# A change to a kernel

A Trainium2 kernel in raw Bass. Each change is traced through the code before it is run; then its result is given, and at the end why.

## The inputs

From the reference program:

~~~python
D_MODEL = 1024
BATCH = 1
SEQ = 512
DEPTH = 2
HEAD_DIM = 64
GROUP_HEADS = 4
GROUP_WIDTH = GROUP_HEADS * HEAD_DIM
N_GROUPS = 4
MIX_WIDTH = N_GROUPS * GROUP_WIDTH
BLOCK = 128
NEG_INF = -1e30
FOX_H = GROUP_HEADS
FOX_BIAS_INIT = 3.0
MLA_H = GROUP_HEADS
MLA_Q_RANK = D_MODEL // 4
MLA_KV_RANK = D_MODEL // 8
MLA_NOPE = HEAD_DIM
MLA_ROPE = HEAD_DIM // 2
MLA_V = HEAD_DIM
ROPE_THETA = 10000.0
SB_H = GROUP_HEADS
SWA_H = GROUP_HEADS
SWA_KV_H = 2
WINDOW = 128
D_FF = ((8 * D_MODEL + 767) // 768) * 256
ALPHA = (2.0 * DEPTH) ** 0.25
BETA = (8.0 * DEPTH) ** -0.25
SPLIT_SIZES = (
    FOX_H * HEAD_DIM, FOX_H * HEAD_DIM, FOX_H * HEAD_DIM, FOX_H,
    MLA_Q_RANK, MLA_KV_RANK, MLA_ROPE,
    SB_H * HEAD_DIM, SB_H * HEAD_DIM, SB_H * HEAD_DIM,
    SWA_H * HEAD_DIM, SWA_KV_H * HEAD_DIM, SWA_KV_H * HEAD_DIM,
)
IN_WIDTH = sum(SPLIT_SIZES)
MIX_WIDTH_2 = D_MODEL
DA_WIDTH = MIX_WIDTH_2 // 2
SC_WIDTH = MIX_WIDTH_2 // 4
DA_HEAD_DIM = 64
Q_BLOCK = 128
def setup_inputs(seed=0):
    out = dict(first_inputs(seed))
    for name, value in second_inputs(seed + 1).items():
        if name != "x":
            out[name + "_2"] = value
    return out
def setup_inputs(seed=0):
    import zlib
    import numpy as np
    out = dict(_drawn_inputs(seed))
    spreads = {}
    factors = {'fox_b_f': 26.392,
     'mla_g_q': 8.0,
     'mla_g_kv': 4.183,
     'swa_sinks': 3.68,
     'mix_g': 2.832,
     'ffn1_norm_2': 4.28,
     'lam_k1_2': 5.857,
     'lam_k2_2': 8.0,
     'subln_gain_2': 20.45,
     'lru_conv_b_2': 13.626,
     'lru_ba_2': 170.939,
     'lru_bx_2': 64.0,
     'ffn2_norm_2': 6.345,
     'final_norm_2': 21.102,
     'mix_norm_2': 3.077,
     'lru_wa_2': 3.109}
    for name, (base, spread) in spreads.items():
        noise = np.random.default_rng([zlib.crc32(name.encode()), seed]).standard_normal(out[name].shape)
        drawn = base * np.exp(spread * noise) if base else spread * noise
        out[name] = __import__('jax').numpy.asarray(drawn.astype(out[name].dtype))
    for name, factor in factors.items():
        out[name] = (out[name] * factor).astype(out[name].dtype)
    return out
~~~

## The kernel

This version passes the check below. Parts that the changes do not touch are left out, as marked.

~~~python
from contextlib import ExitStack, contextmanager
import math
import numpy as np
import concourse.bass as bass
from concourse import mybir
F32 = mybir.dt.float32
F32R = mybir.dt.float32r
ALU = mybir.AluOpType
ACT = mybir.ActivationFunctionType
AX = mybir.AxisListType
P = 128
D = 1024
S = 512
DEPTH = 2
HD = 64
DC = D // P
TT = S // P
# ... lines 18 to 31 left out
C1 = dict(mix_g=0, ln1_g=8, ln1_b=16, ln2_g=24, ln2_b=32, g_q=40, g_kv=42, b_f=43, sink=44)
# ... lines 33 to 38 left out
GROUPS = ("fox", "mla", "stick", "swa")
# ... lines 40 to 51 left out
PAIRS = dict(fox=((0, 1), (2, 3)), mla=((0, 1), (2, 3)), stick=((0, 1), (2, 3)), swa=((0, 2), (1, 3)))
TURN_LAG = 2
HEAD = (("w", 0), ("x", 0), ("x", 1), ("w", 1), ("x", 2), ("x", 3), ("w", 2), ("x", 4), ("x", 5), ("w", 3), ("x", 6), ("x", 7))
HEAD_LAG = 2
STREAM = [(tag, p, i) for tag in GROUPS for p in range(2) for i in range(TT)]
GROUP_ITEMS = 2 * TT
FILLERS = ((("sq", 0), 0, 3), (("sk", 0), 3, 6), (("sq", 1), 6, 8), (("sk", 1), 8, 10), (("sv", 0), 10, 12),
           (("sv", 1), 12, 14), (("sv", 2), 14, 16), (("sv", 3), 16, 18), ("wk", 18, 20), (("wq", 0), 20, 22),
           (("wq", 1), 22, 25))
LAST_STICK = 3 * GROUP_ITEMS - 1
EARLY_ROWS = 2
OPEN_OUTS = 3
ROWS_STEP = 27
APPLY_STEP = 28
OUTS_IN_STREAM = 3
OUT_CHUNK = dict(fox=0, mla=2, stick=4, swa=6)
DIFF_ITEMS = [(h, i) for h in range(4) for i in range(TT)]
DIFF_LAG = 2
# ... lines 70 to 74 left out
def diff_filler_chunks(n):
    for key, begin, end in DIFF_FILLERS:
        if begin <= n < end:
            at = [DC * k // (end - begin) for k in range(end - begin + 1)]
            return key, range(at[n - begin], at[n - begin + 1])
    return None, ()
def diff_filler_ended(n):
    return next((key for key, _, end in DIFF_FILLERS if end == n), None)
def head_ending_at(n):
    return DIFF_ITEMS[n][0] if 0 <= n < len(DIFF_ITEMS) and DIFF_ITEMS[n][1] == TT - 1 else None
def item_at(n):
    return STREAM[n] if 0 <= n < len(STREAM) else None
def pair_ending_at(n):
    item = item_at(n)
    return item[:2] if item and item[2] == TT - 1 else None
def first_block(tag, i):
    return max(i - 1, 0) if tag == "swa" else 0
def turned_at(i):
    return i * (i + 1) // 2
def filler_chunks(n):
    for key, begin, end in FILLERS:
        if begin <= n < end:
            at = [DC * k // (end - begin) for k in range(end - begin + 1)]
            return key, range(at[n - begin], at[n - begin + 1])
    return None, ()
def filler_ended(n):
    return next((key for key, _, end in FILLERS if end == n), None)
def group_at(n, behind):
    g, at = divmod(n - GROUP_ITEMS - behind, GROUP_ITEMS)
    return GROUPS[g] if at == 0 and 0 <= g < len(GROUPS) - 1 else None
def t5_parts(bank):
    out = []
    for m in range(8):
        lo, hi = max(m * T5W, bank * S), min((m + 1) * T5W, (bank + 1) * S)
        if lo < hi:
            out.append((m, lo - bank * S, slice(lo - m * T5W, hi - m * T5W)))
# ... lines 111 to 137 left out
class Signal:
# ... lines 139 to 148 left out
        for key in mine:
# ... lines 150 to 157 left out
        if self.here(key) in known:
            return self.here(key)
        return key if key in known else next(k for k in ((layer, DEPTH - 1, key) for layer in LAYERS) if k in known)
    def done(self, key, n=1):
        key = self.here(key)
        assert key not in self.events, (self.name, key)
        self.total += n
        self.events[key] = [self.total, {}]
        self.open[-1].append(key)
        self.counts.found[self.name] = self.events
        return self.sem, n
    def number(self, key, rounds=None):
        known = self.counts.known
        return self.count(self.find(key), rounds) if known else 1
    def count(self, found, rounds=None):
        value, loops = self.counts.known[self.name][found]
        here = {name: i for name, _, i in self.counts.loops}
# ... lines 175 to 177 left out
    def after(self, key, rounds=None):
        return self.sem, self.number(key, rounds)
    def before(self, key):
# ... lines 181 to 186 left out
    def slot(self, key, depth):
        if not self.counts.known:
            return 0
        value, loops = self.counts.known[self.name][self.find(key)]
        assert all(each % depth == 0 for each, _ in loops.values()), (self.name, key, loops)
        return (value - self.credit - 1) % depth
def build(nc, t, known):
    counts = Counts(known)
    loop = counts.loop
    with ExitStack() as ctx:
        def sb(name, shape, dt=F32):
            return ctx.enter_context(nc.sbuf_tensor(name, shape, dt))
        def overlay(*entries):
            with ExitStack() as scope:
                return [scope.enter_context(nc.sbuf_tensor(*entry)) for entry in entries]
# ... lines 202 to 214 left out
        ones = sb("ones", [P, P])
        zero = sb("zero", [P, 2])
        par1 = sb("par1", [P, N1])
        par2 = sb("par2", [P, N2 + 2])
        small = sb("small", [P, 128])
# ... lines 220 to 223 left out
        shift_weights, _, ln_sum, ln_squares, ln_square = overlay(
            ("shift_weights", [P, P], F32R), ("ahead_of_sums", [P, S - P], F32), ("ln_sum", [P, S], F32), ("ln_squares", [P, S], F32),
            ("ln_square", [P, 2, S], F32))
        _, shift_source = overlay(("ahead_of_squares", [P, 2 * S], F32), ("shift_source", [P, S], F32R))
        tails, = overlay(("tails", [P, 4, S], F32))
        _, t5_lo = overlay(("factor_kept", [P, S], F32), ("t5_lo", [P, 8, 256], F32R))
# ... lines 230 to 241 left out
        _, probs, probs_t = overlay(("kept_through_attention", [P, 30, S], F32), ("probs", [P, 8, S], F32),
# ... lines 243 to 248 left out
        _, da_k, mix_hi_late, da_v, _, sc_c, factor_squared, lru_x, lru_g, xr, gate_r, _, _, mix_lo_heads = overlay(
# ... lines 250 to 258 left out
        bucket_of, rel, rel_far, rel_rows, rel_hi, rel_lo, bucket_r, _, t5_row = overlay(
# ... lines 260 to 265 left out
        bank_s = [ctx.enter_context(nc.psum_tensor(f"bank_s{i}", [P, S], F32)) for i in range(4)]
        stat_bank = bank_s[3]
        out_in_scores = bank_s[1]
        def first_place(c, s):
            return ln_square[:, c % 2, HALVES[(c // 2) % 2 if s else 0]]
        def factor_banks(s):
            return bank_s[1 + s], bank_s[0 if s else 3]
        running_sum, running_squares = bank_s[2], bank_s[3]
        def latent_rows_bank(n):
            return bank_s[2 + n]
        def final_column(tile):
            return (bank_s[3], bank_s[3], bank_s[1], bank_s[2])[tile][:, tile % 2:tile % 2 + 1]
        def final_factor(s):
            return bank_s[3 if s else 0][:, HALVES[0]]
        def mix_row_bank(g):
            return bank_s[0] if g == 2 else bank_s[3]
# ... lines 282 to 302 left out
        s_read = signal("s_read", 4)
# ... lines 304 to 308 left out
        act_step = signal("act_step")
# ... lines 310 to 313 left out
        value = signal("value")
        centered = signal("centered")
        scaled = signal("scaled")
        factor_ready = signal("factor_ready")
        row_max = signal("row_max")
        probs_ready = signal("probs_ready")
        added = signal("added")
        product = signal("product")
        dve_step = signal("dve_step")
        def row_bank(h):
            return bank_s[s_read.slot(("diff", 3, TT - 1, h % 2), 4)]
        def early_end_bank(c):
            return bank_s[s_read.slot(("diff", 3, TT - 2, c), 4)]
        def end_kept(c):
            return (end_read if c < 2 else v_read).after(("wout", c))
        block = ctx.enter_context(nc.Block())
        @block.sync
        def _(sp):
# ... lines 332 to 341 left out
            with loop(sp, "stream", UNITS // SLOTS - 1) as i:
                for u in range(SLOTS):
                    sp.wait_ge(*w_split.before(("unit", u)))
                    sp.dma_start(raw[:, u, :], t["w_stream"][i + 1, u]
                                 ).then_inc(*raw_in[u].done("unit", 16))
            for s, cut in enumerate(HALVES):
# ... lines 348 to 352 left out
        def _(pool):
# ... lines 354 to 357 left out
            pool.memset(ones[:, :], 1.0).then_inc(*fills.done("ones"))
            pool.wait_ge(*fills.after("ones"))
            with loop(pool, "stream", UNITS // SLOTS - 1):
                for u in range(SLOTS):
                    pool.wait_ge(*raw_in[u].after("unit"))
                    for n, (left, cut) in enumerate(((half_used, slice(0, UNIT // 2)), (w_used, slice(UNIT // 2, UNIT)))):
                        pool.wait_ge(left.sem, w_split.before(("unit", u))[1])
# ... lines 365 to 370 left out
        def _(pe):
            def a_bank(key):
                pe.wait_ge(*a_read.before(key))
                return bank_a[a_read.slot(key, 2)]
            def v_bank(key):
                pe.wait_ge(*v_read.before(key))
                return bank_v[v_read.slot(key, 2)]
            def s_banks(keys):
                pe.wait_ge(*s_read.before(keys[-1]))
                return [bank_s[s_read.slot(key, 4)] for key in keys]
            def unit(key):
                pe.wait_ge(w_split.sem, w_used.number(key))
                return w_used.slot(key, SLOTS)
# ... lines 384 to 389 left out
            def project(key, bank, wait=None, hi=xn_hi, lo=xn_lo, inside={}):
                u = unit(key)
                b = bank(key)
                for c in range(DC):
# ... lines 394 to 397 left out
                    mm = mm3(b[:, :], *w_tile(u, c), hi[:, c, :], lo[:, c, :], c == 0, c == DC - 1)
# ... lines 399 to 421 left out
            def token_sums(key, source, n=0, bank=stat_bank):
                for tile in range(TT):
                    mm = pe.matmul(bank[:, n + tile:n + tile + 1], source[:, tile * P:(tile + 1) * P],
                                   ones[:, 0:1], start=True, stop=True, skip_group_check=True)
# ... lines 426 to 431 left out
            def spread(tag, groups=1):
                pe.wait_ge(*factor_ready.after(tag))
                for g in range(groups):
                    to_rows(bank_s[g], g * TT).then_inc(*sums.done((tag, "spread", g)))
# ... lines 436 to 441 left out
            def ln_shift_sum(tag):
                pe.wait_ge(*added.after((tag, "first")))
                pe.matmul(bank_s[0][:, :], shift_weights[:, :], shift_source[:, :], start=True, stop=True
                          ).then_inc(*sums.done((tag, "shift")))
            def ln_stats(tag, s):
# ... lines 447 to 453 left out
                for n, sources in enumerate((of_sums, of_squares)):
                    for _, ready in sources:
                        pe.wait_ge(*ready)
                    for t in range(2):
                        column = bank_s[0][:, 4 * s + 2 * n + t:4 * s + 2 * n + t + 1]
                        tile = slice((2 * s + t) * P, (2 * s + t + 1) * P)
                        for k, (source, _) in enumerate(sources):
                            mm = pe.matmul(column, source[:, tile], ones[:, 0:1], start=k == 0, stop=k == len(sources) - 1,
# ... lines 462 to 538 left out
            def final_sums(s, opened, closed):
                for tile in (2, 3, 0, 1):
                    column, rows = final_column(tile), slice(tile * P, (tile + 1) * P)
                    if tile // 2 in opened:
                        pe.matmul(column, work[:, 2, rows], ones[:, 0:1], start=True, stop=False, skip_group_check=True)
                    if tile // 2 in closed:
                        mm = pe.matmul(column, work[:, (DC - 1) % 2, rows], ones[:, 0:1], start=False, stop=True,
# ... lines 546 to 550 left out
            def down(tag, norm=None, done=1):
                for c in range(DC):
                    halves = HALVES if norm and c == DC - 1 else (slice(0, S),)
                    for s, cut in enumerate(halves):
                        key = (tag, "down", c, s) if len(halves) > 1 else (tag, "down", c)
                        b = v_bank(key)
                        for f in range(FC):
# ... lines 558 to 560 left out
                            u = w_used.slot((tag, "wd", i // 8), SLOTS)
# ... lines 562 to 609 left out
            def bias_table():
# ... lines 611 to 613 left out
                for n in range(6):
                    b = bank_s[n] if n < 4 else a_bank(("t5", n))
                    for m, at, cut in t5_parts(n):
                        out = b[:, at:at + cut.stop - cut.start]
# ... lines 618 to 637 left out
            def pair_values(tag, p):
                values_of = dict(fox=lambda j, h: fox_v[:, j, half(h)], mla=lambda j, h: mla_v[:, j, half(h)],
                                 stick=lambda j, h: sw_v[:, j, half(h)],
                                 swa=lambda j, h: sw_v[:, j, 256 + h // 2 * HD:256 + (h // 2 + 1) * HD])[tag]
                for h in PAIRS[tag][p]:
# ... lines 643 to 646 left out
                for i in range(TT):
                    for j in range(first_block(tag, i), i + 1):
                        for k, h in enumerate(PAIRS[tag][p]):
# ... lines 650 to 652 left out
            def fox_scores(pair, i):
                n, cut = (i + 1) * P, slice(i * P, (i + 1) * P)
                for h, b in pair:
                    r, c = half(h % 2), h // 2
                    pe.matmul(b[:, 0:n], qmix[r, c, cut], fox_k[r, c, 0:n], start=True, stop=True)
                for h, b in pair:
# ... lines 659 to 661 left out
            def mla_scores(pair, i):
                n, cut = (i + 1) * P, slice(i * P, (i + 1) * P)
                for h, b in pair:
# ... lines 665 to 667 left out
            def stick_scores(pair, i):
                n = (i + 1) * P
                for h, b in pair:
                    r = half(h % 2)
                    pe.matmul(b[:, 0:n], qmix[r, 4 + h // 2, i * P:n], sb_k[r, h // 2, 0:n], start=True, stop=True)
                for h, b in pair:
                    pe.matmul(b[:, i * P:n], ident_r[:, :], strict_r[:, :], start=False, stop=True,
                              skip_group_check=True).then_inc(*scores_ready.done(("stick", h, i)))
# ... lines 676 to 684 stand in the diff
                    pe.matmul(b[:, 0:n - lo], ident_r[:, :], alibi[:, h, 256 - (n - lo):256],
                              start=False, stop=True, skip_group_check=True).then_inc(*scores_ready.done(("swa", h, i)))
            filler_bank = {}
            def sv_chunks(tile, chunks):
                first = w_used.slot(("sv", "unit", 0), SLOTS)
                assert first + 3 <= SLOTS
# ... lines 691 to 704 left out
            def filler(n):
# ... lines 706 to 713 left out
                u = unit(key) if 0 in chunks else w_used.slot(key, SLOTS)
# ... lines 715 to 720 left out
            def mix_row(g):
                if g == EARLY_ROWS:
                    pe.wait_ge(*s_read.after(("swa", PAIRS["swa"][1][1], TT - 1)))
# ... lines 724 to 726 left out
            def attention_inputs(tag, p):
                if (tag, p) == ("fox", 0):
                    pe.wait_ge(*a_read.after(("fq", 1)))
                    pe.wait_ge(*v_read.after(("fk", 1)))
                    pe.wait_ge(*act_step.after("aug"))
                    pe.wait_ge(*dve_step.after("aug"))
                if (tag, p) == ("mla", 0):
                    pe.wait_ge(*dve_step.after(("mla_q", 3)))
                    pe.wait_ge(*dve_step.after("kr"))
                    pe.wait_ge(*act_step.after(("uv", 1)))
                if tag == "stick":
                    pe.wait_ge(*v_read.after(("sk", p)))
                if tag == "swa":
                    pe.wait_ge(*v_read.after(("wq", p)))
            def attention():
                scores = dict(fox=fox_scores, mla=mla_scores, stick=stick_scores, swa=swa_scores)
                for n in range(len(STREAM) + TURN_LAG + 1):
                    if item_at(n):
                        tag, p, i = item_at(n)
                        if i == 0:
                            attention_inputs(tag, p)
                        if n == 1:
                            pe.wait_ge(*act_step.after(("uv", 1)))
                        scores[tag](list(zip(PAIRS[tag][p], s_banks([(tag, h, i) for h in PAIRS[tag][p]]))), i)
                    if group_at(n - 1, 5):
                        early_sums(group_at(n - 1, 5), added.after((group_at(n - 1, 5), "squares")), group_squares[:, 0, :])
                    if n == len(STREAM):
                        unit(("wo", 2))
                        pe.wait_ge(*s_read.after(("swa", PAIRS["swa"][1][1], TT - 2)))
                    if 0 <= n - len(STREAM) < OUTS_IN_STREAM:
                        out_chunks(out_in_scores, 2, (n - len(STREAM),))
# ... lines 758 to 761 left out
                    if item_at(m):
                        tag, p, i = item_at(m)
                        for k, h in enumerate(PAIRS[tag][p]):
# ... lines 765 to 768 left out
            def diff():
                def scores(item):
                    h, i = item
                    n, cut = (i + 1) * P, slice(i * P, (i + 1) * P)
                    lo = max(i - 1, 0) * P
                    banks = s_banks([("diff", h, i, m) for m in range(2)])
                    for m, b in enumerate(banks):
                        pe.matmul(b[:, 0:n], mix2[half(m), h, cut], da_k[half(m), h, 0:n], start=True, stop=True)
                    for m, b in enumerate(banks):
                        pe.matmul(b[:, lo:n], ident_r[:, :], t5_hi[:, 2 * h + m, 256 - (n - lo):256],
                                  start=False, stop=True, skip_group_check=True)
                        pe.matmul(b[:, lo:n], ident_r[:, :], t5_lo[:, 2 * h + m, 256 - (n - lo):256],
# ... lines 781 to 791 left out
                def filler(n):
# ... lines 793 to 797 left out
                    u = unit(key) if 0 in chunks else w_used.slot(key, SLOTS)
# ... lines 799 to 805 left out
                def end_chunks(c, ks):
                    u = w_used.slot(("wout", c), SLOTS)
# ... lines 808 to 815 left out
                def open_end(c):
                    unit(("wout", c))
                    if c < 2:
                        pe.wait_ge(*s_read.after(("diff", 3, TT - 2, 1)))
# ... lines 820 to 854 left out
                pe.wait_ge(*s_read.after(("diff", 3, TT - 1, 1)))
# ... lines 856 to 877 left out
            pe.wait_ge(*fills.after("ones"))
            for l in counts.laps("layer1"):
# ... lines 880 to 887 left out
                pe.wait_ge(*added.after(("lat", "pair")))
# ... lines 889 to 967 left out
        def _(act):
            def a_bank(key):
                return bank_a[a_read.slot(key, 2)]
            def split_hi(tag, c, source, dest=xn_hi):
                act.activation(dest[:, c, :], source, ACT.Copy).then_inc(*x_hi.done((tag, c)))
            def split_hi_half(tag, c, s, source):
                act.activation(xn_hi[:, c, HALVES[s]], source, ACT.Copy).then_inc(*x_hi.done((tag, c, s)))
# ... lines 975 to 980 left out
            def copy_bank(key, ready, out, rows=slice(0, P), n=S, func=ACT.Copy, **kw):
# ... lines 982 to 992 left out
            def keep_sums(key, g):
                act.wait_ge(*sums.after((key, "sum")))
                act.activation(small[:, g * TT:(g + 1) * TT], a_bank(key)[:, 0:TT], ACT.Copy).then_inc(*a_read.done(key))
            def gained(tag, column, ready):
                for c in range(DC):
                    ready(c)
                    act.activation(xn_hi[:, c, :], resid[:, c, :], ACT.Copy, scale=par2[:, column + c:column + c + 1]
# ... lines 1000 to 1003 left out
            def final_norm():
# ... lines 1005 to 1010 left out
                act.activation(small[:, 30:31], ones[:, 0:1], ACT.Sqrt).then_inc(*act_step.done(("final", "root_table")))
                for s, cut in enumerate(HALVES):
# ... lines 1013 to 1024 left out
            def norm_ln(tag, columns, last=False):
                g, b = (C1[x] for x in columns)
# ... lines 1027 to 1037 left out
                def apply(s, at):
                    cut = HALVES[s]
                    for c in range(DC):
                        gain, bias = par1[:, g + c:g + c + 1], par1[:, b + c:b + c + 1]
# ... lines 1042 to 1047 left out
                        if c in at:
                            at[c]()
                act.activation(small[:, 30:31], ones[:, 0:1], ACT.Sqrt).then_inc(*act_step.done((tag, "root_table")))
# ... lines 1051 to 1064 left out
            def ffn(tag):
                def hidden(k, at, gate, up, h):
# ... lines 1067 to 1070 left out
                    act.activation(h_hi[:, at, :], work[:, 2 + k:3 + k, :], ACT.Copy
# ... lines 1072 to 1077 left out
            def ffn_scaled(tag, stats, done=1):
                def leave_bank(key):
                    act.wait_ge(*w_used.after(key))
                    act.activation(work[:, key[2], :], a_bank(key)[:, :], ACT.Copy).then_inc(*a_read.done(key))
                root(stats, 1)
                def hidden(k, at, gate, up, h):
# ... lines 1084 to 1087 left out
                    act.activation(work[:, k, :], work[:, k, :], ACT.Silu).then_inc(*gated.done(key))
                    act.wait_ge(*product.after((tag, h, k)))
                    act.activation(h_hi[:, at, :], work[:, 2 + k:3 + k, :], ACT.Copy).then_inc(*x_hi.done((tag, h, k)))
                for n in range(done):
                    for k in range(2):
                        hidden(k, slice(2 * n + k, 2 * n + k + 1), f"gate{n}", f"up{n}", f"h{n}")
                with loop(act, tag, FC // 2 - done) as i:
                    for k in range(2):
                        hidden(k, bass.ds(i * 2 + (2 * done + k), 1), "gate", "up", "h")
            def exp_item(key, slot, n, item):
                act.wait_ge(*row_max.after(key))
                b = bank_s[s_read.slot(key, 4)]
                act.activation(slot[:, 0:n], b[:, 0:n], ACT.Exp, bias=small[:, 32 + item:33 + item],
                               accum_out=small[:, 64 + item:65 + item]).then_inc(*s_read.done(key))
            def keep_turned(n):
                h, i = DIFF_ITEMS[n]
                key = ("diff", h, i)
                if i == 0 and h >= 2:
                    act.wait_ge(*sums.after(("diff", "out", h - 2)))
                act.wait_ge(*turned.after(key))
                act.activation(probs2_t[:, h % 2, turned_at(i):turned_at(i) + i + 1, :],
                               a_bank(key)[:, 0:(i + 1) * P].rearrange("p (j q) -> p j q", q=P), ACT.Copy
                               ).then_inc(*a_read.done(key))
            heads = [(h, i) for h in range(4) for i in range(TT)]
            def keep_pair(m):
                tag, p, i = item_at(m)
                lo, n = first_block(tag, i), i + 1 - first_block(tag, i)
                if i == 0 and m:
                    act.wait_ge(*sums.after((STREAM[m - 1][0], "out", STREAM[m - 1][1])))
                for k, h in enumerate(PAIRS[tag][p]):
                    act.wait_ge(*turned.after((tag, h, i)))
                    act.activation(probs_t[:, k, turned_at(i) + lo:turned_at(i) + i + 1, :],
                                   a_bank((tag, h, i))[:, 0:n * P].rearrange("p (j q) -> p j q", q=P), ACT.Copy
                                   ).then_inc(*a_read.done((tag, h, i)))
            def stick_item(n):
                tag, p, i = item_at(n)
                w = (i + 1) * P
                for k, h in enumerate(PAIRS["stick"][p]):
                    key = ("stick", h, i)
                    b = bank_s[s_read.slot(key, 4)]
                    act.wait_ge(*scores_ready.after(key))
                    act.activation(probs[:, (2 * n + k) % 8, 0:w], b[:, 0:w], ACT.Sigmoid
                                   ).then_inc(*act_step.done((*key, "beta")))
                    if item_at(n - 2)[0] == "stick":
                        _, q, j = item_at(n - 2)
                        act.wait_ge(*dve_step.after(("stick", PAIRS["stick"][q][k], j, "products")))
                    act.activation(work[:, (2 * n + k) % 4, 0:w], b[:, 0:w], ACT.Sigmoid, scale=-1.0
                                   ).then_inc(*s_read.done(key))
            def softmax_item(n):
                tag, p, i = item_at(n)
# ... lines 1138 to 1143 stand in the diff
                act.wait_ge(*v_read.after(("uq", 3)))
                for n in range(len(STREAM) + TURN_LAG):
                    if n == 3 * GROUP_ITEMS:
                        mix_root(0, EARLY_ROWS)
                    if n == LAST_STICK + TURN_LAG:
                        keep_pair(LAST_STICK)
                    if item_at(n):
# ... lines 1151 to 1156 stand in the diff
                        keep_sums(group_at(n, 5), GROUPS.index(group_at(n, 5)))
                    if n == APPLY_STEP + 1:
                        act.wait_ge(*w_used.after(("wq", 1)))
                    if 0 <= n - APPLY_STEP - 1 < 4:
                        mix_hi_chunk(n - APPLY_STEP - 1)
                    if n == len(STREAM) + 1:
                        mix_root(2, 1)
# ... lines 1164 to 1178 left out
            act.sem_inc(s_read.sem, 4)
            act.wait_ge(*fills.after("eps"))
            act.activation(small[:, 31:32], zero[:, 0:1], ACT.Copy).then_inc(*act_step.done("copy_table"))
            for kind, n in HEAD:
# ... lines 1183 to 1185 left out
                else:
                    act.wait_ge(*raw_in[n].after("head"))
                    act.activation(w_hi[:, n, :], raw[:, n, :], ACT.Copy).then_inc(*first_hi.done(n))
# ... lines 1189 to 1191 left out
            act.activation(ident_r[:, :], ident[:, :], ACT.Copy).then_inc(*act_step.done("ident_r"))
            act.activation(mask_r[:, :], work[:, 0, 0:P], ACT.Copy).then_inc(*act_step.done("mask_r"))
            act.activation(strict_r[:, :], work[:, 0, P:2 * P], ACT.Copy).then_inc(*act_step.done("strict_r"))
            act.dma_start(par2[:, :], t["par2"][0]).then_inc(*par2_in.done("first", 16))
            for l in counts.laps("layer1"):
# ... lines 1197 to 1200 left out
                act.dma_start(par1[:, :], t["par1"][l]).then_inc(*par_in.done("par1", 16))
# ... lines 1202 to 1214 left out
                act.activation(f[:, 1, :], f[:, 0, :], ACT.Abs).then_inc(*act_step.done("f_abs"))
                act.wait_ge(*act_step.after("f_abs"))
                act.activation(f[:, 1, :], f[:, 1, :], ACT.Exp, scale=-1.0).then_inc(*act_step.done("f_exp"))
                act.wait_ge(*act_step.after("f_exp"))
                act.activation(f[:, 1, :], f[:, 1, :], ACT.Ln, bias=ones[0:4, 0:1]).then_inc(*act_step.done("f_ln"))
                latent(2)
                act.wait_ge(*par_in.after("tables1"))
                act.activation(alibi[:, :, :], mla_v[:, :, :], ACT.Copy).then_inc(*act_step.done("alibi_r"))
# ... lines 1223 to 1230 left out
                for h in range(4):
                    for r, part in ((0, 2), (64, 3)):
                        ins = act.activation(aug_q[r:r + 4, h, :], work[0:4, part, :], ACT.Copy, scale=ident[0:4, h:h + 1])
                ins.then_inc(*act_step.done("aug"))
                for tile in (0, 2):
                    copy_bank(("fv", tile), sums, fox_v[:, tile, :], n=256)
                for h in range(4):
                    act.wait_ge(*(sums.after(("uq", h)) if h < 3 else w_used.after("uq")))
                    act.activation(mla_q[0:HD, h, :], bank_v[v_read.slot(("uq", h), 2)][0:HD, :], ACT.Copy, scale=96.0 ** -0.5
                                   ).then_inc(*act_step.done(("q_plain", h)))
                for p in range(2):
                    act.wait_ge(*sums.after(("uk", p)))
                    act.activation(mla_k[0:HD, 2 * p, :], a_bank(("uk", p))[0:HD, :], ACT.Copy)
                    copy_bank(("uk", p), sums, mla_k[0:HD, 2 * p + 1, :], rows=slice(HD, P))
                for n, tiles in enumerate(UV_TILES):
                    k = len(tiles)
                    act.wait_ge(*(sums.after(("uv", n)) if n == 0 else w_used.after("ukv")))
                    act.activation(mla_v[:, tiles[0]:tiles[0] + k, :],
                                   latent_rows_bank(n)[:, 0:k * 256].rearrange("p (t c) -> p t c", t=k),
                                   ACT.Copy).then_inc(*act_step.done(("uv", n)))
                attention()
                group_square("swa")
                mix_hi_of(2)
                keep_sums("swa", 3)
# ... lines 1255 to 1267 left out
            for l in counts.laps("layer2"):
# ... lines 1269 to 1276 left out
                for n in range(2):
                    act.wait_ge(*value.after(("lg", n)))
                    act.activation(lru_g[:, n, :], lru_g[:, n, :], ACT.Gelu_apprx_tanh).then_inc(*act_step.done(("gelu", n)))
                act.wait_ge(*par_in.after("tables2"))
                act.activation(t5_hi[:, :, :], t5, ACT.Copy).then_inc(*act_step.done("t5_hi"))
                lam = par2[:, C2["lam"]:C2["lam"] + 2]
                act.activation(small[:, 96:98], lam, ACT.Abs).then_inc(*act_step.done("lam_abs"))
                act.wait_ge(*act_step.after("lam_abs"))
                act.activation(small[:, 98:100], small[:, 96:98], ACT.Exp, scale=-1.0).then_inc(*act_step.done("lam_exp"))
                act.wait_ge(*sums.after("lam_sums"))
                act.activation(small[:, 66:68], stat_bank[:, 8:10], ACT.Exp).then_inc(*act_step.done("lam_sums"))
# ... lines 1288 to 1293 left out
                for c in range(2):
                    act.activation(lru_a[:, c, :], gate_r[:, c, :], ACT.Exp, scale=small[:, 104 + c:105 + c]
                                   ).then_inc(*act_step.done(("lru_a", c)))
                    act.activation(gate_r[:, c, :], gate_r[:, c, :], ACT.Tanh, scale=small[:, 102 + c:103 + c]
                                   ).then_inc(*act_step.done(("tanh", c)))
                for c in range(2):
                    act.wait_ge(*dve_step.after(("mult2", c)))
                    act.activation(gate_r[:, c, :], gate_r[:, c, :], ACT.Sqrt).then_inc(*act_step.done(("mult", c)))
# ... lines 1302 to 1355 left out
        def _(dve):
# ... lines 1357 to 1423 left out
            def norm_ln(tag, ready, last=False):
# ... lines 1425 to 1475 left out
                def apply(s, at):
                    cut, (rstd, offset) = HALVES[s], factor_banks(s)
                    dve.wait_ge(*sums.after((tag, "rstd", s)))
                    for n in range(DC + 2):
# ... lines 1480 to 1491 left out
                        if n in at:
                            at[n]()
                if last:
                    dve.tensor_tensor(small[:, 64:72], par1[:, C1["ln2_g"]:C1["ln2_g"] + DC],
                                      par2[:, C2["ffn1"]:C2["ffn1"] + DC], ALU.mult)
                    dve.tensor_tensor(small[:, 72:80], par1[:, C1["ln2_b"]:C1["ln2_b"] + DC],
                                      par2[:, C2["ffn1"]:C2["ffn1"] + DC], ALU.mult).then_inc(*dve_step.done((tag, "gained")))
                dve.tensor_scalar(shift_weights[:, :], ones[:, :], -1.0 / (2 * P), None, ALU.mult).then_inc(*dve_step.done((tag, "shift_weights")))
# ... lines 1500 to 1508 left out
                for c in range(2):
                    dve.tensor_tensor(resid[:, c, :], resid[:, c, :], bank_s[0][:, :], ALU.add).then_inc(*centered.done((tag, c)))
# ... lines 1511 to 1533 left out
            def ffn(tag):
                def hidden(k, at, gate, up, h):
# ... lines 1536 to 1539 left out
                    hidden_lo(tag, k, at, h)
# ... lines 1541 to 1545 left out
            def hidden_lo(tag, k, at, h):
                dve.wait_ge(*x_hi.after((tag, h, k)))
                dve.tensor_tensor(h_lo[:, at, :], work[:, 2 + k:3 + k, :], h_hi[:, at, :].bitcast(F32),
                                  ALU.subtract).then_inc(*x_lo.done((tag, h, k)))
            def ffn_scaled(tag, stats, done=1):
                factor(stats)
                def hidden(k, at, gate, up, h):
# ... lines 1553 to 1563 left out
                    hidden_lo(tag, k, at, h)
# ... lines 1565 to 1580 left out
            def final_norm():
# ... lines 1582 to 1588 left out
                for s, cut in enumerate(HALVES):
# ... lines 1590 to 1606 left out
            heads = [(h, i) for h in range(4) for i in range(TT)]
            def half(n):
                return slice(n * HD, (n + 1) * HD)
            def largest(n):
                tag, p, i = item_at(n)
                width = min(i + 1, 2) * P + 1 if tag == "swa" else (i + 1) * P
# ... lines 1613 to 1618 stand in the diff
            def normalize(n):
                tag, p, i = item_at(n)
                width = min(i + 1, 2) * P + 1 if tag == "swa" else (i + 1) * P
                at = 2 * (n % GROUP_ITEMS)
                heads_of = PAIRS[tag][p]
                dve.wait_ge(*s_read.after((tag, heads_of[1], i)))
                step(dve.reciprocal(small[:, 96 + at:98 + at], small[:, 64 + at:66 + at]), (tag, p, i, "inverse"))
                for k, h in enumerate(heads_of):
                    slot = probs[:, (2 * n + k) % 8, 0:width]
                    dve.tensor_scalar(slot, slot, small[:, 96 + at + k:97 + at + k], None, ALU.mult
                                      ).then_inc(*probs_ready.done((tag, h, i)))
            def break_stick(n):
                tag, p, i = item_at(n)
                w = (i + 1) * P
                for k, h in enumerate(PAIRS["stick"][p]):
                    key, at = ("stick", h, i), 2 * n + k
                    tail, beta = tails[:, at % 4, :], probs[:, at % 8, :]
                    dve.wait_ge(*s_read.after(key))
                    step(dve.tensor_tensor_scan(tail[:, 0:w][:, ::-1], work[:, at % 4, 0:w][:, ::-1],
                                                zero[:, 0:1].to_broadcast([P, w]), 1.0, ALU.mult, ALU.add),
                         (*key, "products"))
                    dve.tensor_tensor(beta[:, 0:w - 1], beta[:, 0:w - 1], tail[:, 1:w], ALU.mult
                                      ).then_inc(*probs_ready.done(key))
            def keep_filler(key):
                if key[0] == "sv":
                    tile = key[1]
                    dve.wait_ge(*(sums.after(key) if tile < TT - 1 else w_used.after(("sv", "unit", 2))))
# ... lines 1646 to 1654 left out
            def attention():
                for n in range(len(STREAM) + TURN_LAG + 2):
                    if filler_ended(n):
                        keep_filler(filler_ended(n))
                    if item_at(n) and item_at(n)[0] != "stick":
                        largest(n)
                    if item_at(n - 1):
                        (break_stick if item_at(n - 1)[0] == "stick" else normalize)(n - 1)
# ... lines 1663 to 1674 left out
                    if n == len(STREAM):
# ... lines 1676 to 1678 left out
                    if n == len(STREAM) + 2:
                        mix_factors(2, 1)
                    late = 3 if pair_ending_at(n - TURN_LAG - 3) == ("swa", 0) else 2
                    ended = pair_ending_at(n - TURN_LAG - late)
                    if ended and (ended != ("swa", 0) or late == 3):
# ... lines 1684 to 1695 left out
            def mix_apply_chunk(c):
# ... lines 1697 to 1702 left out
                ins = dve.scalar_tensor_tensor(out=work[:, c % 4, :], in0=qmix[:, c, :], scalar=col(par1, C1, "mix_g", c),
# ... lines 1704 to 1728 left out
            dve.wait_ge(*fills.after("ones"))
# ... lines 1730 to 1741 left out
            dve.wait_ge(*act_step.after("strict_r"))
            for l in counts.laps("layer1"):
# ... lines 1744 to 1746 left out
                for r in (0, 64):
                    dve.tensor_copy(aug_k[r:r + 4, :], ones[r:r + 4, 0:1].to_broadcast([4, S]))
                    dve.tensor_copy(aug_q[r + 32:r + 36, :, :], one_hot)
                if l == 0:
                    rows_flat = t5_row[:, :, :].rearrange("p m w -> p (m w)")
                    for n in range(4):
                        dve.wait_ge(*sums.after(("t5", n)))
                        dve.tensor_copy(rows_flat[:, n * S:(n + 1) * S], bank_s[n][:, :]).then_inc(*dve_step.done(("t5", n)))
# ... lines 1755 to 1757 left out
                dve.tensor_scalar(work[0:4, 0, :], b[0:4, :], par1[0:4, C1["b_f"]:C1["b_f"] + 1], None, ALU.add
# ... lines 1759 to 1769 left out
                add_pair(("lat", "pair"), mla_q[:, 0, :], mla_q[:, 1, :])
# ... lines 1771 to 1775 left out
                dve.wait_ge(*act_step.after("f_ln"))
# ... lines 1777 to 1797 left out
                for h in range(4):
# ... lines 1799 to 1802 left out
                    dve.wait_ge(*act_step.after(("q_plain", h)))
# ... lines 1804 to 1828 left out
            for l in counts.laps("layer2"):
# ... lines 1830 to 1859 left out
                dve.wait_ge(*act_step.after("lam_exp"))
# ... lines 1861 to 1873 left out
                dve.wait_ge(*act_step.after("lam_sums"))
# ... lines 1875 to 1886 left out
                for c in range(2):
                    dve.wait_ge(*act_step.after(("tanh", c)))
# ... lines 1889 to 1893 left out
                for c in range(2):
# ... lines 1895 to 1897 left out
                    dve.wait_ge(*act_step.after(("mult", c)))
# ... lines 1899 to 1901 left out
                    dve.wait_ge(*act_step.after(("gelu", c)))
# ... lines 1903 to 1947 left out
                dve.wait_ge(*act_step.after("t5_hi"))
# ... lines 1949 to 1960 left out
                for n in range(len(heads) + 1):
# ... lines 1962 to 1970 left out
                    if 1 <= n <= len(heads):
                        h, i = heads[n - 1]
                        w, k, slot = (i + 1) * P, 2 * ((n - 1) % 8), (n - 1) % 4 * 2
                        dve.wait_ge(*s_read.after(("diff", h, i, 1)))
# ... lines 1975 to 2077 left out
def _parameters(a):
    pairs = [0, 2, 1, 3]
    par1 = np.zeros((DEPTH, P, N1), np.float32)
# ... lines 2081 to 2114 left out
def _tables():
    at = np.arange(P)
# ... lines 2117 to 2137 left out
def arrays(inputs):
    a = {k: np.asarray(v) for k, v in inputs.items()}
    par1, par2, lru_w = _parameters(a)
# ... lines 2141 to 2163 left out
~~~

## The check

Each version is built for the chip and then run in the instruction-level simulator with its race detector on. The run must end, and the outputs must be finite and agree with the reference within bounds. A version can fail by a data race, a semaphore race, a deadlock, NaN or inf, wrong values, a read of memory that it has not written, or a refusal by the build. The simulator fills memory that was never written with NaN and refuses most reads of bytes that still belong to an earlier tile.

## Change 1, to the kernel above

~~~diff
--- before.py
+++ after.py
@@ -676,9 +676,6 @@
             def swa_scores(pair, i):
                 lo, n, cut = max(i - 1, 0) * P, (i + 1) * P, slice(i * P, (i + 1) * P)
                 for h, b in pair:
-                    pe.matmul(b[:, n - lo:n - lo + 1], ones[0:1, :], par1[0:1, C1["sink"] + h:C1["sink"] + h + 1],
-                              start=True, stop=True)
-                for h, b in pair:
                     r = half(h // 2)
                     pe.matmul(b[:, 0:n - lo], qmix[r, 6 + h % 2, cut], swa_k[r, lo:n], start=True, stop=True)
                 for h, b in pair:
@@ -1138,6 +1135,14 @@
                 width = min(i + 1, 2) * P + 1 if tag == "swa" else (i + 1) * P
                 for k, h in enumerate(PAIRS[tag][p]):
                     exp_item((tag, h, i), probs[:, (2 * n + k) % 8, :], width, 2 * (n % GROUP_ITEMS) + k)
+            def write_sinks(n):
+                _, p, i = item_at(n)
+                at = min(i + 1, 2) * P
+                for k, h in enumerate(PAIRS["swa"][p]):
+                    key, before = ("swa", h, i), item_at(n - 2)
+                    act.wait_ge(*s_read.after((before[0], PAIRS[before[0]][before[1]][k], before[2])))
+                    act.activation(bank_s[s_read.slot(key, 4)][:, at:at + 1], par1[:, C1["sink"] + h:C1["sink"] + h + 1], ACT.Copy
+                                   ).then_inc(*act_step.done((*key, "sink")))
             def attention():
                 act.wait_ge(*w_used.after("ukv"))
                 act.wait_ge(*x_lo.after(("lat", 2)))
@@ -1151,6 +1156,8 @@
                         (stick_item if item_at(n)[0] == "stick" else softmax_item)(n)
                     if item_at(n - TURN_LAG) and n != LAST_STICK + TURN_LAG:
                         keep_pair(n - TURN_LAG)
+                    if item_at(n) and item_at(n + 2) and item_at(n + 2)[0] == "swa":
+                        write_sinks(n + 2)
                     if group_at(n, 3):
                         group_square(group_at(n, 3))
                     if group_at(n, 5):
@@ -1613,6 +1620,8 @@
                 for k, h in enumerate(PAIRS[tag][p]):
                     key = (tag, h, i)
                     at = 32 + 2 * (n % GROUP_ITEMS) + k
+                    if tag == "swa":
+                        dve.wait_ge(*act_step.after((*key, "sink")))
                     dve.wait_ge(*scores_ready.after(key))
                     dve.tensor_reduce(small[:, at:at + 1], bank_s[s_read.slot(key, 4)][:, 0:width], AX.X, ALU.max, negate=True
                                       ).then_inc(*row_max.done(key))
~~~

### Trace

1. The hunks, in diff order.
   - `swa_scores` loses its first loop, the PE matmul of `ones[0:1, :]` by `par1[0:1, sink+h]` into column `n - lo` of the score bank.
   - `write_sinks(n)` is new on ScalarE. It waits on `s_read`, copies `par1[:, sink+h]` (128 partitions, one column) into column `at` of a `bank_s` bank, and increments `act_step` under `(*key, "sink")`.
   - ScalarE `attention` calls `write_sinks(n + 2)` after `keep_pair(n - TURN_LAG)`.
   - VectorE `largest` gains a wait on that `act_step` event for swa items.

2. Column and width. For i = 0, PE has lo = 0, n = 128, so the old column was 128; the new `at` is min(1, 2)*128 = 128. For i = 1, lo = 0, n = 256, and both give 256. For i = 3, lo = 256, n = 512, and both give 256. The reads in `largest` and `softmax_item` use `min(i + 1, 2) * P + 1`, which is 129 or 257 and ends exactly on that column. No index is off.

3. Trips of the call. `STREAM` has 32 items, 8 per group, so swa is 24 to 31. The condition holds for n = 22 to 29, and each swa item gets one write. At n = 22, `item_at(22)` is ("stick", 1, 2), so `before` names heads 2 and 3 of stick; at n = 29 it is ("swa", 1, 1), heads 1 and 3. The names exist in `PAIRS`, and `s_read` is done per head in the same k order. Two heads per item over four banks means item n+2 reuses item n's banks, head k on head k. The bank selected is the right one.

4. Does ScalarE overwrite a bank that is still being read? For a stick item the `s_read` increment is on the second Sigmoid, the last printed reader of that bank. For a swa item it is on the exp, which followed `row_max`. The wait in `write_sinks` names exactly those events, so earlier readers are finished.

5. Is the write legal? The output is fp32 in PSUM from ScalarE, one element per partition, a 4-byte dtype. The Trainium skill's PSUM page allows that. `par1` is fp32 in SBUF, with all 128 partitions as input. Row 0 of the sink columns was the only row read before; whether rows 1 to 127 hold the same value depends on `_parameters`, whose lines are left out. The name `par1` itself is DMAed whole by `act.dma_start(par1[:, :], ...)`, so those bytes are written.

6. Does the accumulation lose the sink? The remaining first matmul writes `b[:, 0:n - lo]` with `start=True`, and the alibi matmul writes the same columns. The PSUM page says the first matmul of a group clears written-bits over the whole bank but leaves the data of columns that it does not write. Column 128 or 256 is not in either output, so a value placed there by ScalarE survives whether it lands before or after. The values are not the difficulty.

7. What orders PE's matmuls for item n+2 against this ScalarE write? PE obtains the banks through `s_banks`, which does `pe.wait_ge(*s_read.before(keys[-1]))`. For item 24 that is the `s_read` event of the use four back, item 22, head 3. `write_sinks(24)` waits on the events of the same item 22. Both sides are thus released by the same event: one increment opens the bank to PE and to ScalarE together. PE has no wait on `act_step` for `(*key, "sink")`; the only consumer of that event is `largest` on VectorE.

8. Could another PE wait imply it? On ScalarE, iteration 22 runs `stick_item(22)`, `keep_pair(20)`, then `write_sinks(24)`. The printed loop bounds give the turns a lag of two: ScalarE keeps item n-2 in iteration n, and PE runs to `len(STREAM) + TURN_LAG + 1`. Before the scores of item 24, PE has reached at most the turn of item 21, in iteration 23. `bank_a` has two slots, so that turn needs the `a_read` of `keep_pair(20)`, which precedes `write_sinks(24)` in ScalarE's queue. An event before the write does not order the write. `keep_pair(21)`, which would follow it, is needed only by the turn of item 22, after the scores of item 24. The printed `attention_inputs` adds only `v_read.after(("wq", p))`, a reader of filler banks. The turn's own line for `m` and the filler body are left out; nothing printed closes the gap.

9. A middle trip, n = 26: `softmax_item(26)` increments `s_read` for heads 0 and 2; PE may at once write both banks for item 28, `b[:, 0:128]` for i = 0. ScalarE then does `keep_pair(24)` and writes column 128 of the same two banks. Last trip, n = 29: PE writes columns 0 to 255 of item 31's banks while ScalarE writes column 256. The bytes are disjoint, but the PSUM page states that a PE write and a ScalarE write in one bank and quadrant collide even at disjoint columns, and that guarding must go by bank and quadrant. All four quadrants are shared by both accesses here.

10. The reverse order, PE first and then ScalarE, is also absent: `write_sinks` waits on nothing from `scores_ready` of item n+2. So neither direction is ordered.

11. Does the new wait deadlock? `largest(24)` waits on a write issued in ScalarE iteration 22. That iteration needs `turned` of item 20 and no result of item 24. At n = 29 the write for item 31 itself waits on exps of item 29, and before it ScalarE needs `turned` of item 27. No cycle appears. `act_step` increments come from ScalarE alone under unique keys, so no two engines feed its count.

12. Weighing. The columns, slots, read-after-write through VectorE and deadlock questions close. The possible fault in the unseen rows of `par1` would give wrong values later. The two writers of one PSUM bank, released by the same `s_read` event, are unordered for all eight swa items, and the race detector meets them at the scores. The forecast is a data race by PSUM bank conflict.

Verdict before the run: it fails with a data race (chance of passing: 9 in 100).

### Result

The version failed with a data race.

~~~text
PsumBankConflict: PSUM bank conflict (core 0): PE WRITE(bank_s0) and the earlier Activation WRITE(bank_s0) both use PSUM bank 4, partitions 0-31, and nothing orders them: the earlier instruction is Activation instruction #176 and engine PE is only synchronized with Activation instructions through #175.
Prior Instruction I-12026 : ACT Activation wait:S[s_read]>=49 out=[dt.float32@bank_s0_set+128:[[512, 128], [1, 1]]] in=[dt.float32@par1_set+44:[[48, 128], [1, 1]], 0, 1, 0] func=ActivationFunctionType.Copy  update:S[act_step]++1
Current Instruction I-1494 :  PE Matmult wait:S[s_read]>=50 out=[dt.float32@bank_s0_set:[[512, 128], [1, 128]]] in=[dt.float32@swa_k_set:[[512, 64], [1, 128]], dt.float32@qmix_set+3072:[[4096, 64], [1, 128]]] start_tensor_calc=True stop_tensor_calc=True tile_size=(64, 128) tile_position=(0, 0) 
~~~

## Trying a fix

Steps 7 and 9 found this fault. The message shows it on bank_s0: Activation instruction #176 writes column 128 after s_read>=49, PE starts at s_read>=50 and is synchronized only through #175. In `swa_scores`, PE must wait for each head's `act_step` sink event, which covers both matmuls.

~~~diff
--- before.py
+++ after.py
@@ -678,4 +678,5 @@
                 for h, b in pair:
                     r = half(h // 2)
+                    pe.wait_ge(*act_step.after(("swa", h, i, "sink")))
                     pe.matmul(b[:, 0:n - lo], qmix[r, 6 + h % 2, cut], swa_k[r, lo:n], start=True, stop=True)
                 for h, b in pair:
~~~

The wait puts each sink write before both matmuls of its bank, and the start flag leaves the sink column's data in place. A cycle is unlikely: the write for item n+2 follows `keep_pair(n - 2)`, whose turn PE issues before the scores of item n+2. The main remaining risk is the left-out `_parameters`: if rows 1 to 127 of the sink columns do not repeat row 0, the values come out wrong. A left-out early user of `bank_s` is a smaller risk. Chance of passing: 72 in 100.

The patched version passed the check.

The patched version passes in the simulator and was not run on a chip. It cures the fault: both matmuls of a head now follow that head's sink write. It gives up their overlap with the sink copy. The `largest` wait on the sink is now redundant, because `scores_ready` follows the same write. The order of turn and scores, in the forecast and in the try's argument against a cycle, rests on the left-out line for `m`.

## Why change 1 failed

The deciding rule is the Trainium skill's PSUM page: guard by bank and quadrant. It measured mostly dropped ScalarE writes and error status 1004 on trn2, so on a chip the sink could be lost whenever the two writes overlapped.

Before the change PE wrote the sink itself, in its own queue, and its wait on `s_read` was enough.

The trace in hindsight. The forecast was right, and by the real cause. Step 7 decided it.

Step 7 errs in "one increment opens the bank to PE and to ScalarE together", and step 12 repeats it in "released by the same `s_read` event": for the first head ScalarE waits for 49 and PE for 50.

Step 9's "PE may at once write both banks for item 28" is likely false too, by step 8's own argument: PE's turn of item 25 comes before those scores and needs the `a_read` of `keep_pair(24)`. Only the sink copies after `keep_pair(24)` are open to the race.

Step 12's "unordered for all eight swa items", and step 9's last trip, are likely false for item 31. `keep_sums("stick")` follows `write_sinks(31)` in ScalarE's queue at n = 29. With two `bank_a` slots, PE's turn of item 28's second head needs that `a_read` before item 31's scores. Seven items remain; not run.

Step 8 rested on the left-out line for `m`; #175 beside #176 fits it. The patched version settles the doubt about `par1` rows and the survival of the sink column, in the simulator only.

To carry over. When a write into a PSUM bank moves from PE to another engine, check that some wait orders the new write against PE's accesses to that bank and quadrant, before or after them. A wait that counts only the last read before both does not; disjoint columns in one bank and quadrant do not help.
